# A change to a kernel

A Trainium2 kernel in Tile. Each change is traced through the code before it is run; then its result is given, and at the end why.

## The inputs

From the reference program:

~~~python
D_MODEL = 1024
BATCH = 1
SEQ = 1024
DEPTH = 2
N_A_LAYERS = DEPTH // 2
N_B_LAYERS = DEPTH - N_A_LAYERS
SSM_WIDTH = D_MODEL
GROUP = 16
N_GROUPS = SSM_WIDTH // GROUP
STATE = 64
DT_MIN = 1e-3
DT_MAX = 1e-1
N_HEADS = 16
HEAD_DIM = D_MODEL // N_HEADS
ATTN_WIDTH = N_HEADS * HEAD_DIM
Q_BLOCK = 128
EPS = 1e-6
kernel_name = "yoco_s5_fox_adaln_hybrid"
_drawn_inputs = setup_inputs
def setup_inputs(seed: int = 0) -> dict:
    key = jax.random.key(seed)
    ks = iter(jax.random.split(key, 40))
    f32 = jnp.float32
    def nrm(shape, scale):
        return scale * jax.random.normal(next(ks), shape, f32)
    D, E, G, P, NA, NB = D_MODEL, SSM_WIDTH, N_GROUPS, STATE, N_A_LAYERS, N_B_LAYERS
    AW, H = ATTN_WIDTH, N_HEADS
    inp = {}
    inp['x'] = nrm((BATCH, SEQ, D), 1.0)
    inp['c'] = nrm((BATCH, D), 1.0)
    inp['a_norm_g'] = 1.0 + nrm((NA, D), 0.02)
    inp['a_mod_w'] = nrm((NA, D, 3 * D), 0.5 * D ** -0.5)
    inp['a_mod_b'] = nrm((NA, 3 * D), 0.02)
    inp['a_w_in'] = nrm((NA, D, 2 * E), D ** -0.5)
    inp['a_log_dt'] = jax.random.uniform(next(ks), (NA, G), f32, math.log(DT_MIN), math.log(DT_MAX))
    inp['a_A_re'] = -0.5 + nrm((NA, G, P), 0.01)
    inp['a_A_im'] = math.pi * jnp.broadcast_to(jnp.arange(P, dtype=f32), (NA, G, P)) + nrm((NA, G, P), 0.01)
    inp['a_B_re'] = nrm((NA, G, P, GROUP), (2 * GROUP) ** -0.5)
    inp['a_B_im'] = nrm((NA, G, P, GROUP), (2 * GROUP) ** -0.5)
    inp['a_C_re'] = nrm((NA, G, GROUP, P), 0.5)
    inp['a_C_im'] = nrm((NA, G, GROUP, P), 0.5)
    inp['a_D'] = nrm((NA, E), 1.0)
    inp['a_w_glu'] = nrm((NA, E, E), E ** -0.5)
    inp['a_b_glu'] = nrm((NA, E), 0.02)
    inp['a_w_out'] = nrm((NA, E, D), E ** -0.5)
    inp['kv_norm_g'] = 1.0 + nrm((D,), 0.02)
    inp['kv_mod_w'] = nrm((D, 2 * D), 0.5 * D ** -0.5)
    inp['kv_mod_b'] = nrm((2 * D,), 0.02)
    inp['kv_w'] = nrm((D, 2 * AW + H), D ** -0.5)
    inp['kv_f_bias'] = jax.random.uniform(next(ks), (H,), f32, 1.0, 4.0)
    inp['k_norm_g'] = 1.0 + nrm((HEAD_DIM,), 0.02)
    inp['b_norm_g'] = 1.0 + nrm((NB, D), 0.02)
    inp['b_mod_w'] = nrm((NB, D, 3 * D), 0.5 * D ** -0.5)
    inp['b_mod_b'] = nrm((NB, 3 * D), 0.02)
    inp['b_w_in'] = nrm((NB, D, 2 * AW), D ** -0.5)
    inp['q_norm_g'] = 1.0 + nrm((NB, HEAD_DIM), 0.02)
    inp['b_w_out'] = nrm((NB, AW, D), AW ** -0.5)
    return inp
def setup_inputs(seed=0):
    import zlib
    import numpy as np
    out = dict(_drawn_inputs(seed))
    spreads = {}
    factors = {'a_norm_g': 8.0,
     'a_mod_b': 7.971,
     'a_A_re': 8.0,
     'a_b_glu': 8.0,
     'kv_norm_g': 8.0,
     'kv_mod_b': 8.0,
     'k_norm_g': 8.0,
     'b_norm_g': 8.0,
     'b_mod_b': 7.332,
     'q_norm_g': 8.0}
    for name, (base, spread) in spreads.items():
        noise = np.random.default_rng([zlib.crc32(name.encode()), seed]).standard_normal(out[name].shape)
        drawn = base * np.exp(spread * noise) if base else spread * noise
        out[name] = jnp.asarray(drawn.astype(out[name].dtype))
    for name, factor in factors.items():
        out[name] = (out[name] * factor).astype(out[name].dtype)
    return out
~~~

## The kernel

This version passes the check below. Parts that the changes do not touch are left out, as marked.

~~~python
import itertools
import math
from contextlib import ExitStack
import numpy as np
import concourse.bass as bass
import concourse.tile as tile
from concourse import mybir
from concourse.bass_utils import run_bass_kernel_spmd
from concourse.masks import make_identity
F32 = mybir.dt.float32
F32R = mybir.dt.float32r
BF16 = mybir.dt.bfloat16
AF = mybir.ActivationFunctionType
ALU = mybir.AluOpType
PSUM = bass.MemoryType.PSUM
DRAM = bass.MemoryType.DRAM
P = 128
D = 1024
KT = D // P
L = 1024
NG = 64
GC = 16
NS = 64
TC = 8
NCH = L // TC
NH = 16
HD = 64
HL = L // 2
EPS = 1e-6
BIG = 1e30
MAGIC = 12582912.0
LOOK = 2
U_FIRST = 4
GLU_MOD = 5
F_ROWS, Z_END = 2, 2
Z_FIRST, Z_STEP = 8, 2
ORDER = ((0, 0), (0, 1), (0, 2), (0, 3), (1, 0), (1, 1), (1, 2), (1, 3))
OUT_SEQ = ((0, 0), (1, 0), (0, 1), (1, 1), (2, 0), (2, 1), (3, 0), (3, 1),
           (4, 0), (5, 0), (6, 0), (7, 0), (6, 1), (7, 1), (4, 1), (5, 1))
PI_LO = 3.1415925
def trunk(tc, a, out):
    nc = tc.nc
    V, S, G, T, Q = nc.vector, nc.scalar, nc.gpsimd, nc.tensor, nc.sync
    top = ExitStack()
    with top:
        cst = top.enter_context(tc.tile_pool(name="cst", bufs=1))
        wpool = top.enter_context(tc.tile_pool(name="wpool", bufs=2))
        apool = top.enter_context(tc.tile_pool(name="apool", bufs=1))
        dram = top.enter_context(tc.tile_pool(name="dram", bufs=1, space=DRAM))
        pj = top.enter_context(tc.tile_pool(name="pj", bufs=2, space=PSUM))
        modx = ExitStack()
        modp = modx.enter_context(tc.tile_pool(name="modp", bufs=2, side="right"))
        def ctile(shape, nm, dt=F32):
            return cst.tile(shape, dt, name=nm, tag=nm)
# ... lines 55 to 63 left out
        c_b = modp.tile([P, D], F32, name="c_b", tag="c_b", bufs=1)
        Q.dma_start(out=c_b, in_=a["c"].broadcast_to([P, D]))
        Q.dma_start(out=vecs, in_=a["vecs"])
        vec, at0 = {}, 0
        for nm, w in (("a_g", 8), ("kv_g", 8), ("b_g", 8), ("b_glu", 8), ("kg", 1), ("qg", 1), ("modb", 64)):
            vec[nm] = vecs[:, at0:at0 + w]
            at0 += w
        fb_t = ctile([NH, 1], "fb_t")
        def weight_strip(src, shape, l_eng=None, pool=None):
            raw = (pool or wpool).tile(shape, F32, name="w_raw", tag="w_raw", bufs=2 if pool else 1)
            Q.dma_start(out=raw, in_=src)
            hi = wpool.tile(shape, F32R, name="w_hi", tag="w_hi")
            lo = wpool.tile(shape, F32R, name="w_lo", tag="w_lo")
            split(raw, hi, lo, None, l_eng)
            return hi, lo
        def copy_on(eng, o, i):
            if eng is S:
                S.activation(o, i, AF.Copy)
            elif eng is G:
                G.tensor_scalar(out=o, in0=i, scalar1=1.0, scalar2=0.0, op0=ALU.mult, op1=ALU.add)
            else:
                V.tensor_copy(out=o, in_=i)
        def split(x, hi, lo, h_eng=None, l_eng=None):
            copy_on(h_eng or S, hi, x)
            (l_eng or V).tensor_tensor(out=lo, in0=x, in1=hi.bitcast(F32), op=ALU.subtract)
        def act_tiles(more=0):
            return [[[apool.tile([P, HL + more * i], F32R, name=f"a{p}{k}_{i}", tag=f"a{p}{k}_{i}") for i in range(2)]
                     for k in range(KT)] for p in "HL"]
        def project_part(ps, w, act, half, ks, k0=0, k1=KT - 1):
            for k in ks:
                for n, (wt, at) in enumerate(((0, 0), (0, 1), (1, 0))):
                    T.matmul(ps, w[wt][:, k, :], act[at][k][half], start=(k == k0 and n == 0), stop=(k == k1 and n == 2))
        def project(w, act, half, nm):
            ps = pj.tile([P, HL], F32, name="pj_" + nm, tag="pj")
            project_part(ps, w, act, half, range(KT))
            return ps
        def project_late(w, act, nm):
            ps = [pj.tile([P, HL], F32, name=f"pj_{nm}{i}", tag="pj") for i in range(2)]
            for ks in (range(KT - 1), range(KT - 1, KT)):
                for i in range(2):
                    project_part(ps[i], w, act, i, ks)
            return ps
        S.activation(c_b, c_b, AF.Silu)
        mod = ctile([P, 64], "mod")
        def gemv(mw, n):
            V.tensor_tensor_reduce(out=mw, in0=mw, in1=c_b, scale=1.0, scalar=0.0,
                                   op0=ALU.mult, op1=ALU.add, accum_out=mod[:, n:n + 1])
        def modulate(n0, n1):
            for n in range(n0, n1):
                mw = mwp.tile([P, D], F32, name="modw", tag="modw")
                Q.dma_start(out=mw, in_=a["modw"][n])
                gemv(mw, n)
        def mod_bias(lo, hi, nm):
            t = ctile([P, hi - lo], nm)
            V.tensor_tensor(out=t, in0=mod[:, lo:hi], in1=vec["modb"][:, lo:hi], op=ALU.add)
            return t
        def mod_scale(lo, hi, g, nm):
            t = mod_bias(lo, hi, nm)
            V.scalar_tensor_tensor(out=t, in0=t, scalar=1.0, in1=g, op0=ALU.add, op1=ALU.mult)
            V.tensor_scalar(out=t, in0=t, scalar1=-0.5, scalar2=None, op0=ALU.mult)
            return t
        def neg2_rsqrt(v, r, ps, o):
            S.activation(v, ps, AF.Identity, bias=eps_t)
            S.activation(r, v, AF.Ln)
            S.activation(r, r, AF.Exp, scale=-0.5)
            V.tensor_tensor(out=v, in0=v, in1=r, op=ALU.mult)
            V.tensor_tensor(out=v, in0=v, in1=r, op=ALU.mult)
            V.scalar_tensor_tensor(out=o, in0=v, scalar=-3.0, in1=r, op0=ALU.add, op1=ALU.mult)
        def modulated(x, k, i, s, sh, act, pool=None, l_eng=None):
            sl = slice(HL * i, HL * i + HL)
            h = pool.tile([P, HL], F32, name="hmod", tag="hmod", bufs=2) if pool else x[k][:, sl]
            S.activation(act[0][k][i], x[k][:, sl], AF.Identity, scale=s[:, k:k + 1], bias=sh[:, k:k + 1])
            V.tensor_scalar(out=h, in0=x[k][:, sl], scalar1=s[:, k:k + 1], scalar2=sh[:, k:k + 1], op0=ALU.mult, op1=ALU.add)
            (l_eng or V).tensor_tensor(out=act[1][k][i], in0=h, in1=act[0][k][i].bitcast(F32), op=ALU.subtract)
        z_d = dram.tile([D, 2, HL], F32, name="z_d", tag="z_d")
        u_d = dram.tile([D, TC, NCH], F32, name="u_d", tag="u_d")
        y_d = dram.tile([KT, P, 8 * NCH], F32, name="y_d", tag="y_d")
        def y_rows(e):
            return y_d[e].rearrange("(i c) (g k) -> (c g) i k", c=GC, k=NCH)
        l0 = ExitStack()
        with l0:
            s5 = l0.enter_context(tc.tile_pool(name="s5", bufs=1, reuse_waits="tile"))
            x0x = ExitStack()
            xp = x0x.enter_context(tc.tile_pool(name="xp", bufs=1, reuse_waits="tile"))
            pj0 = x0x.enter_context(tc.tile_pool(name="pj0", bufs=1, space=PSUM, reuse_waits="tile"))
            tmp = x0x.enter_context(tc.tile_pool(name="s5tmp", bufs=1, reuse_waits="tile"))
            are = tmp.tile([P, NG], F32, name="are")
            aim = tmp.tile([P, NG], F32, name="aim")
            ldt = tmp.tile([NG, 1], F32, name="ldt")
# ... lines 153 to 156 left out
            def tt(o, x, y, op, eng=V):
                eng.tensor_tensor(out=o, in0=x, in1=y, op=op)
            def mul(o, x, y, eng=V):
                tt(o, x, y, ALU.mult, eng)
            def halves(nm, top_v, bot_v):
                t = s5.tile([P, 1], F32, name=nm, tag=nm)
                G.memset(t[0:64], top_v)
                G.memset(t[64:128], bot_v)
                return t
# ... lines 166 to 171 left out
            ebase = tmp.tile([P, NG], F32, name="ebase")
            G.memset(ebase, e32)
            def exp_exact(o, y, t, base):
                G.tensor_tensor(out=o, in0=base, in1=y, op=ALU.pow)
                V.tensor_scalar(out=t, in0=y, scalar1=ecorr, scalar2=1.0, op0=ALU.mult, op1=ALU.add)
                mul(o, o, t)
            dt1 = tmp.tile([NG, 1], F32, name="dt1")
            dt1t = tmp.tile([NG, 1], F32, name="dt1t")
            exp_exact(dt1, ldt, dt1t, ebase[0:NG, 0:1])
            ddt = tmp.tile([NG, NG], F32, name="ddt")
            V.tensor_scalar(out=ddt, in0=ident[0:NG, 0:NG], scalar1=dt1, scalar2=None, op0=ALU.mult)
            onest = tmp.tile([NG, P], F32, name="onest")
            G.memset(onest, 1.0)
            dps = pj0.tile([P, NG], F32, name="dps", tag="dps")
            T.matmul(dps[:, 0:NG], onest, ddt, start=True, stop=True)
            dt = tmp.tile([P, NG], F32, name="dt")
            V.tensor_copy(out=dt, in_=dps[:, 0:NG])
            t0 = tmp.tile([P, NG], F32, name="t0")
            mag = tmp.tile([P, NG], F32, name="mag")
            adt = tmp.tile([P, NG], F32, name="adt")
            adt1 = tmp.tile([P, NG], F32, name="adt1")
            mul(adt, are, dt)
            exp_exact(mag, adt, adt1, ebase)
            q2 = q2x = modp.tile([P, L], F32, name="q2x", tag="q2x", bufs=1)
            biz = ctile([P, KT], "biz")
            act = act_tiles(2)
            w01 = [None] * 2
            s_a, sc1, ga = (ctile([P, 8], nm) for nm in ("s_a", "sc1", "ga"))
            V.tensor_scalar(out=sc1, in0=vec["modb"][:, 8:16], scalar1=1.0, scalar2=None, op0=ALU.add)
            V.tensor_scalar(out=ga, in0=vec["a_g"], scalar1=-0.5, scalar2=None, op0=ALU.mult)
            u01 = [[pj0.tile([P, HL], F32, name=f"u{e}_{c}", tag=f"u{e}_{c}") for c in range(2)] for e in range(2)]
            def mod_tile(n):
                mw = xp.tile([P, D], F32, name="mwx", tag="mwx", bufs=4)
                d = Q.dma_start(out=mw, in_=a["modw"][n])
                gemv(mw, n)
                return d
            CH = ((0, 0, 512), (1, 0, 256), (1, 256, 514))
            TOK = (0, 512, 768)
            def in_part(ps, w, c, ks):
                i, c0, c1 = CH[c]
                for k in ks:
                    for n, (wt, at) in enumerate(((0, 0), (0, 1), (1, 0))):
                        T.matmul(ps[:, 0:c1 - c0], w[wt][:, k, :], act[at][k][i][:, c0:c1],
                                 start=(k == 0 and n == 0), stop=(k == KT - 1 and n == 2))
            wu = pj.tile([P, HL], F32, name="wu", tag="pj")
            for _ in range(18):
                T.matmul(wu[:, 0:P], onesm, onesm, start=True, stop=True)
            mps = [pj.tile([P, HL], F32, name=f"msx{i}", tag="pj") for i in range(2)]
            for k in range(KT):
                mod_tile(8 + k)
                xt = xp.tile([P, L], F32, name="xt", tag="xt", bufs=4)
                Q.dma_start(out=xt, in_=a["xT"][:, k, :])
                if k < 2:
                    w01[k] = weight_strip(a["a_w_in"][k], [P, KT, P])
                V.scalar_tensor_tensor(out=s_a[:, k:k + 1], in0=mod[:, 8 + k:9 + k], scalar=sc1[:, k:k + 1], in1=ga[:, k:k + 1],
                                       op0=ALU.add, op1=ALU.mult)
                for i in range(2):
                    hi, xs = act[0][k][i][:, 0:HL], xt[:, HL * i:HL * i + HL]
                    S.activation(hi, xs, AF.Copy, scale=s_a[:, k:k + 1])
                    last_lo = V.scalar_tensor_tensor(out=act[1][k][i][:, 0:HL], in0=xs, scalar=s_a[:, k:k + 1], in1=hi.bitcast(F32),
                                                     op0=ALU.mult, op1=ALU.subtract).ins
                sq = xp.tile([P, L], F32, name="sqx", tag="sqx", bufs=3)
                sq_end = S.activation(sq, xt, AF.Square).ins
                for i in range(2):
                    T.matmul(mps[i], onesm, sq[:, HL * i:HL * i + HL], start=(k == 0), stop=(k == KT - 1))
            for k in range(KT):
                for e in range(2):
                    for c in range(2):
                        in_part(u01[e][c], w01[e], c, (k,))
            for k in range(KT):
                last_mod = mod_tile(k)
                hi, b = act[0][k][1][:, HL:], vec["modb"][:, k:k + 1]
                m = mod[:, k:k + 1].broadcast_to([P, 2])
                S.activation(hi, m, AF.Identity, bias=b)
                V.scalar_tensor_tensor(out=act[1][k][1][:, HL:], in0=m, scalar=b, in1=hi.bitcast(F32),
                                       op0=ALU.add, op1=ALU.subtract)
            with tc.issue_after(sq_end):
                S.preload_act_table_set("natural_log_exp_and_others")
            vx = xp.tile([P, L], F32, name="vx")
            for i in range(2):
                sl = slice(HL * i, HL * i + HL)
                neg2_rsqrt(vx[:, sl], q2[:, sl], mps[i], q2[:, sl])
            def in_chunks(w, nm, bi, done=None, order=(2, 0, 1)):
                for c in order:
                    if done and c < 2:
                        ps = done[c]
                    else:
                        ps = pj.tile([P, HL], F32, name=f"{nm}_{c}", tag="pj")
                        in_part(ps, w, c, range(KT))
                    n = 512 if c == 0 else 256
                    if c == 2:
                        V.tensor_copy(out=bi, in_=ps[:, n:n + 1])
                    yield TOK[c], n, ps
            def u_strip(e, w=None, done=None):
                w = w or weight_strip(a["a_w_in"][e], [P, KT, P])
                ut = s5.tile([P, TC, NCH], F32, name="ut", tag="ut")
                bi = s5.tile([P, 1], F32, name="bi", tag="bi", bufs=3)
                ets = []
                for t0_, n, ps in in_chunks(w, f"u{e}", bi, done, (0, 1, 2) if e == 2 else (2, 0, 1)):
                    et = s5.tile([P, HL], F32, name="et", tag="et", bufs=3)
                    V.tensor_tensor(out=et[:, 0:n], in0=ps[:, 0:n], in1=q2[:, t0_:t0_ + n], op=ALU.mult)
                    ets.append((t0_, n, et))
                    while ets and (e != 2 or t0_ == TOK[2]):
                        a0, m, x = ets.pop(0)
                        S.activation(ut[:, :, a0 // TC:(a0 + m) // TC].rearrange("p j k -> p k j"),
                                     x[:, 0:m].rearrange("p (k j) -> p k j", j=TC), AF.Identity, bias=bi)
                Q.dma_start(out=u_d[P * e:P * e + P], in_=ut)
            def z_strips(*es):
                for e in es:
                    w = weight_strip(a["a_w_in"][8 + e], [P, KT, P], l_eng=V)
                    ez = [s5.tile([P, TC, 64], F32, name=f"ez{i}", tag="et", bufs=3) for i in range(2)]
                    for t0_, n, ps in in_chunks(w, f"z{e}", biz[:, e:e + 1]):
                        i, k0 = t0_ // HL, t0_ % HL // TC
                        S.activation(ez[i][:, :, k0:k0 + n // TC].rearrange("p j k -> p k j"),
                                     ps[:, 0:n].rearrange("p (k j) -> p k j", j=TC), AF.Copy)
                        if k0 == 0:
                            Q.dma_start(out=z_d[P * e:P * e + P, i], in_=ez[i].rearrange("p j k -> p (j k)"))
            for e in range(U_FIRST):
                if e < 2:
                    u_strip(e, w01[e], u01[e])
                else:
                    u_strip(e)
            gate = ExitStack()
            gate.enter_context(tc.issue_after(last_lo))
            th = tmp.tile([P, 8, NG], F32, name="th")
            mul(th[:, 0], aim, dt)
            for i in range(1, 8):
                S.activation(th[:, i], th[:, 0], AF.Copy, scale=float(4 << i))
            ta, tb = (tmp.tile([P, 8, NG], F32, name=f"ang{i}") for i in range(2))
            V.tensor_scalar(out=ta, in0=th, scalar1=1.0 / (2 * math.pi), scalar2=MAGIC, op0=ALU.mult, op1=ALU.add)
            V.tensor_scalar(out=ta, in0=ta, scalar1=MAGIC, scalar2=None, op0=ALU.subtract)
            c1 = 6.28125
            c2 = float(np.float32(np.round((2 * math.pi - c1) * 2 ** 22) / 2 ** 22))
# ... lines 305 to 310 left out
            S.activation(sn, th[:, 0], AF.Sin)
            S.activation(cs, tb[:, 0], AF.Sin, scale=-1.0, bias=hpi)
            turn = ta
            S.activation(turn[:, 1:], th[:, 1:], AF.Copy, scale=1.0 / (2 * math.pi))
            turn = [turn[:, i + 1].unsqueeze(2) for i in range(7)]
            ylo = s5.tile([P, NG, 16], F32, name="ylo", tag="ylo")
            xhi = s5.tile([P, NG, 8], F32, name="xhi", tag="xhi")
# ... lines 318 to 324 left out
            def st(nm, w=NG):
                return s5.tile([P, w], F32, name=nm, tag=nm)
            pwr = s5.tile([P, NG, 9], F32, name="pwr")
            pwi = s5.tile([P, NG, 9], F32, name="pwi")
            mul(pwr[:, :, 1], mag, cs)
            mul(pwi[:, :, 1], mag, sn)
            def cmul(orr, oi, xr, xi, yr, yi, u, w, eng=V):
                mul(u, xr, yr, eng)
                mul(w, xi, yi, eng)
                tt(orr, u, w, ALU.subtract, eng)
                mul(u, xr, yi, eng)
                mul(w, xi, yr, eng)
                tt(oi, u, w, ALU.add, eng)
            pu = tmp.tile([P, NG, 8], F32, name="pu")
            pw = tmp.tile([P, NG, 8], F32, name="pw")
            minb = [s5.tile([P, 8, 8, GC], F32, name="minb0")]
# ... lines 341 to 347 left out
            rvr = s5.tile([P, NG, 7], F32, name="rvr")
            rvi = s5.tile([P, NG, 7], F32, name="rvi")
# ... lines 350 to 356 left out
            den = tmp.tile([P, NG], F32, name="den")
            cr = tmp.tile([P, NG], F32, name="cr")
            ci = tmp.tile([P, NG], F32, name="ci")
            nr = tmp.tile([P, NG], F32, name="nr")
# ... lines 361 to 363 left out
            V.reciprocal(out=den, in_=den)
            V.tensor_scalar(out=nr, in0=pwr[:, :, 1], scalar1=-1.0, scalar2=None, op0=ALU.add)
            mul(cr, nr, are)
            mul(t0, pwi[:, :, 1], aim)
# ... lines 368 to 370 left out
            mul(t0, nr, aim)
            tt(ci, ci, t0, ALU.subtract)
            mul(ci, ci, den)
            bb = s5.tile([P, NG, GC], F32, name="bb", tag="bb")
            bbs = s5.tile([P, NG, GC], F32, name="bbs", tag="bbs")
            x1m = s5.tile([P, NG, GC], F32, name="x1m", tag="x1m")
            x2m = s5.tile([P, NG, GC], F32, name="x2m", tag="x2m")
            with tc.issue_after(last_mod.ins):
                for o, i0, i1 in ((bb, "B_re", "B_im"), (bbs, "B_im", "B_re"), (x1m, "C_re", "C_im"), (x2m, "C_im", "C_re")):
                    Q.dma_start(out=o[0:64], in_=a[i0])
# ... lines 381 to 386 left out
            for gs in (slice(0, 32), slice(32, 64)):
# ... lines 388 to 392 left out
                mul(bbs[:, gs], bbs[:, gs], crb)
                tt(bbs[:, gs], bbs[:, gs], pb, ALU.subtract)
            dsk = s5.tile([GC, NG], F32, name="dsk")
            Q.dma_start(out=fb_t, in_=a["f_bias"])
            Q.dma_start(out=dsk, in_=a["D"])
            x0x.close()
            s5ps = l0.enter_context(tc.tile_pool(name="s5ps", bufs=1, space=PSUM, reuse_waits="tile"))
            sbm = l0.enter_context(tc.tile_pool(name="sbm", bufs=2, reuse_waits="tile"))
            sb = l0.enter_context(tc.tile_pool(name="sb", bufs=2, reuse_waits="tile"))
            minb.append(sbm.tile([P, 8, 8, GC], F32, name="minb1", tag="minb1", bufs=1))
            G.memset(minb[1], 0.0)
            def s5_tables(e):
                cT, sT = (sb.tile([P, 8, NCH], F32, name=nm, tag=nm) for nm in ("cT", "sT"))
                n8 = slice(8 * e, 8 * e + 8)
                sh = [P, 8, 8, 16]
                tt(sT.rearrange("p g (x y) -> p g x y", y=16), xhi[:, n8].unsqueeze(3).broadcast_to(sh),
                   ylo[:, n8].unsqueeze(2).broadcast_to(sh), ALU.add)
                V.tensor_scalar(out=cT, in0=sT, scalar1=MAGIC, scalar2=-MAGIC, op0=ALU.add, op1=ALU.add)
                tt(sT, sT, cT, ALU.subtract)
                S.activation(cT, sT, AF.Abs)
                S.activation(cT, cT, AF.Sin, scale=-2 * PI_LO, bias=hpi)
                S.activation(sT, sT, AF.Sin, scale=tpi)
                return cT, sT
            def s5_matrices(e):
                kev = sbm.tile([GC, 8, 8, GC], F32, name="kev", tag="kev", bufs=1)
                moa = sbm.tile([P, 8, 9, GC], F32, name="moa", tag="moa")
                min_ = sbm.tile([P, 8, P], F32, name="min_", tag="min_", bufs=1)
                ga_ = slice(8 * e, 8 * e + 8)
                dd = sbm.tile([GC, 8, GC], F32, name="dd", tag="dd")
                shd = [GC, 8, GC]
                mul(dd, dsk[:, ga_].unsqueeze(2).broadcast_to(shd), ident[0:GC, 0:GC].unsqueeze(1).broadcast_to(shd))
                for hb in range(2):
                    g0 = 8 * e + 4 * hb
                    gs = slice(g0, g0 + 4)
                    ls = slice(4 * hb, 4 * hb + 4)
                    wm = sbm.tile([P, 4, GC, TC], F32, name="wm", tag="wm", bufs=1)
                    tm = sbm.tile([P, 4, GC, TC], F32, name="tm", tag="tm", bufs=1)
# ... lines 430 to 436 left out
                    tm2 = sbm.tile([P, 4, 8, GC], F32, name="tm2", tag="tm", bufs=1)
# ... lines 438 to 441 left out
                    ps = s5ps.tile([P, 4, P], F32, name="pin", tag="pk", bufs=2)
# ... lines 443 to 445 left out
                    pk = s5ps.tile([P, 4, P], F32, name="pk", tag="pk", bufs=2)
# ... lines 447 to 455 left out
            def swap_halves(o, x, q=S):
                for hh in range(2):
                    q.dma_start(out=o[64 * hh:64 * hh + 64], in_=x[64 - 64 * hh:128 - 64 * hh])
            def s5_run(e, mats, tabs):
                moa, min_, mi = mats
                cT, sT = tabs
                uu = sb.tile([P, 8, NCH], F32, name="uu", tag="uu")
                loaded.append(Q.dma_start(out=uu, in_=u_d[P * e:P * e + P].rearrange("(g c) j k -> (c j) g k", c=GC)).ins)
                def big(nm, bufs=1):
                    return sb.tile([P, 8, NCH], F32, name=nm, tag=nm, bufs=bufs)
                v1, v2 = big("v1"), big("v2")
                for hb in range(2):
                    vp_ = s5ps.tile([P, 4, P], F32, name="vps", tag="vps", bufs=2)
# ... lines 469 to 484 left out
                mul(sT, sT, r3)
                tt(cT, cT, sT, ALU.subtract)
                yb = big("r1", 2)
                for hb in range(2):
                    py = s5ps.tile([P, 4, P], F32, name="py", tag="py", bufs=2)
# ... lines 490 to 495 left out
            mats, tabs, loaded = {}, {}, []
            for o in ("T0 T1 M0 U4 R0 M1 U5 R1 T2 T3 M2 U6 R2 M3 U7 Z0 R3 T4 T5 M4 Z1 R4 M5 Z2 R5 T6 T7 M6 Z3 R6 M7 Z4 R7 Z5 Z67").split():
                e = int(o[1])
                if o[0] == "U":
                    u_strip(e)
                elif o[0] == "Z":
                    z_strips(*map(int, o[1:]))
                elif o[0] == "T":
                    with tc.high_priority():
                        tabs[e] = s5_tables(e)
                elif o[0] == "M":
                    with tc.high_priority():
                        mats[e] = s5_matrices(e)
                else:
                    with tc.high_priority():
                        s5_run(e, mats.pop(e), tabs.pop(e))
            def part(t, i):
                return t[:, :, 64 * i:64 * i + 64]
            def jk(t):
                return t.rearrange("p (j k) -> p j k", j=TC)
            def kj(t):
                return t.rearrange("p (k j) -> p j k", j=TC)
            def split_part(y, k, i):
                S.activation(jk(act[0][k][i]), part(y, i), AF.Copy)
                V.tensor_tensor(out=jk(act[1][k][i]), in0=part(y, i), in1=jk(act[0][k][i].bitcast(F32)), op=ALU.subtract)
            act = act_tiles()
            yls = []
            for k in range(KT):
                pool, tag = ((s5, "bb"), (s5, "bbs"), (s5, "x1m"), (s5, "x2m"), (sbm, "kev"), (s5, "ut"), (sb, "uu"), (sb, "uu"))[k]
                yls.append(pool.tile([P, TC, NCH], F32, name=f"yl{k}", tag=tag, bufs=2 if tag == "uu" else 1))
                with tc.issue_after(loaded[-1]):
                    last_y = Q.dma_start(out=yls[k], in_=y_rows(k)).ins
            for i in range(2):
                for k in range(KT - 1):
                    split_part(yls[k], k, i)
            for i in range(2):
                split_part(yls[KT - 1], KT - 1, i)
            wg = [weight_strip(a["a_w_glu"][e], [P, KT, P], V) for e in range(2)]
            psg = project_late(wg[0], act, "g0_")
        x1_d = dram.tile([D, L], F32, name="x1_d", tag="x1_d")
        mwp = modx.enter_context(tc.tile_pool(name="mwp", bufs=2, side="right", reuse_waits="tile"))
        lx = ExitStack()
        xnp = lx.enter_context(tc.tile_pool(name="xnp", bufs=1, side="right", reuse_waits="tile"))
        x1 = [xnp.tile([P, L], F32, name=f"x1_{k}", tag=f"x1_{k}") for k in range(KT)]
        l0b = ExitStack()
        wvx = ExitStack()
        with l0b:
            ypx = ExitStack()
            yp = ypx.enter_context(tc.tile_pool(name="yp", bufs=1, reuse_waits="tile"))
            wk = l0b.enter_context(tc.tile_pool(name="wk", bufs=2, side="right", reuse_waits="tile"))
            yd = {}
            q2p = yp.tile([P, 2, TC, 64], F32, name="q2p")
            S.activation(q2p, q2x.rearrange("p (h k j) -> p h j k", h=2, j=TC), AF.Copy)
            yt = [yp.tile([P, TC, NCH], F32, name=f"yt{k}", tag=f"yt{k}") for k in range(KT)]
            for e, i in [(e, i) for e in range(KT - 2) for i in range(2)] + [(e, i) for i in range(2) for e in (KT - 2, KT - 1)]:
                if i == 0 and e >= 2:
                    wg.append(weight_strip(a["a_w_glu"][e], [P, KT, P], V, wk))
                sl = slice(HL * i, HL * i + HL)
                zt = wk.tile([P, HL], F32, name="zt2", tag="zt2")
                zs = wk.tile([P, HL], F32, name="zs", tag="zs")
                sg = wk.tile([P, HL], F32, name="sg", tag="sg")
                with tc.issue_after(last_y):
                    Q.dma_start(out=zt, in_=z_d[P * e:P * e + P, i])
                    if i == 0:
                        yd[e] = Q.dma_start(out=yt[e], in_=y_rows(e)).ins
                    elif e < GLU_MOD:
                        with tc.issue_after(yd[e]):
                            modulate(16 + 3 * e, 19 + 3 * e)
                V.tensor_tensor(out=jk(zt), in0=jk(zt), in1=q2p[:, i], op=ALU.mult)
                S.activation(zs, zt, AF.Sigmoid, bias=biz[:, e:e + 1])
                V.scalar_tensor_tensor(out=zs, in0=zt, scalar=biz[:, e:e + 1], in1=zs, op0=ALU.add, op1=ALU.mult)
                ps = project(wg[e], act, i, f"g{e}_{i}") if e else psg[i]
                S.activation(sg, ps, AF.Sigmoid, bias=vec["b_glu"][:, e:e + 1])
                V.tensor_tensor(out=zs, in0=sg, in1=zs, op=ALU.mult)
                V.tensor_tensor(out=part(yt[e], i), in0=part(yt[e], i), in1=jk(zs), op=ALU.mult)
            act = act_tiles()
            for i in range(2):
                for k in range(KT):
                    split_part(yt[k], k, i)
            ypx.close()
            wv = wvx.enter_context(tc.tile_pool(name="wv", bufs=2, reuse_waits="tile"))
            psa = top.enter_context(tc.tile_pool(name="psa", bufs=3, space=PSUM, side="right", reuse_waits="tile"))
            psb = top.enter_context(tc.tile_pool(name="psb", bufs=3, space=PSUM, side="right", reuse_waits="tile"))
            gate_a = mod_bias(16, 24, "gate_a")
            held, acc, seen = {}, [None] * 2, [0, 0]
            for e, i in OUT_SEQ:
                sl = slice(HL * i, HL * i + HL)
                if e not in held:
                    if len(held) == 2:
                        del held[min(held, key=lambda n: held[n][0])]
                    held[e] = (len(seen) + sum(seen), weight_strip(a["a_w_out"][e], [P, KT, P], V, wk))
                xr = wk.tile([P, HL], F32, name="xr", tag="zt2")
                xd = Q.dma_start(out=xr, in_=a["xT"][:, e, sl]).ins
                n = 16 + 3 * GLU_MOD + sum(seen) - 1
                if sum(seen) and n < 40:
                    with tc.issue_after(xd):
                        modulate(n, n + 1)
                ps = project(held[e][1], act, i, f"o{e}_{i}")
                V.scalar_tensor_tensor(out=kj(x1[e][:, sl]), in0=jk(ps), scalar=gate_a[:, e:e + 1], in1=kj(xr),
                                       op0=ALU.mult, op1=ALU.add)
                Q.dma_start(out=x1_d[P * e:P * e + P, sl], in_=x1[e][:, sl])
                sq = wk.tile([P, HL], F32, name="sq1", tag="sg" if seen[i] else "zs" if i else "acc", bufs=1 if seen[i] == 0 and i == 0 else 2)
                sq_end = S.activation(sq, x1[e][:, sl], AF.Square).ins
                if seen[i] == 0:
                    acc[i] = sq
                elif seen[i] < KT - 1:
                    G.tensor_tensor(out=acc[i], in0=acc[i], in1=sq, op=ALU.add)
                else:
                    if i == 0:
                        with tc.issue_after(sq_end):
                            S.preload_act_table_set("natural_log_exp_and_others")
                    mps = pj.tile([P, HL], F32, name=f"ms1_{i}", tag="pj")
                    T.matmul(mps, onesm, acc[i], start=True, stop=False)
                    T.matmul(mps, onesm, sq, start=False, stop=True)
                    v, r = wk.tile([P, HL], F32, name="rv1", tag="zs"), wk.tile([P, HL], F32, name="rr1", tag="sg")
                    neg2_rsqrt(v, r, mps, q2[:, sl])
                seen[i] += 1
        v_d = dram.tile([L, NH, 2 * HD], F32, name="v_d", tag="v_d")
        k_d = dram.tile([2, D, L], F32, name="k_d", tag="k_d")
        q_d = dram.tile([2, D, L], F32, name="q_d", tag="q_d")
        f_d = dram.tile([NH, L], F32, name="f_d", tag="f_d")
        l1a = ExitStack()
        with l1a:
            hp = l1a.enter_context(tc.tile_pool(name="hp", bufs=2, reuse_waits="tile"))
            nhalf = hp.tile([P, 4], F32, name="nhalf", tag="nhalf", bufs=1)
            G.memset(nhalf, -0.5)
            s_kv = mod_scale(32, 40, vec["kv_g"], "s_kv")
            sh_kv = mod_bias(24, 32, "sh_kv")
            act = act_tiles()
            for i in range(2):
                sl = slice(HL * i, HL * i + HL)
                for k in range(KT):
                    (G if k % 2 else V).tensor_tensor(out=x1[k][:, sl], in0=x1[k][:, sl], in1=q2[:, sl], op=ALU.mult)
                    modulated(x1, k, i, s_kv, sh_kv, act, xnp, G if k % 3 == 1 else V)
            wide_dma, last_kl, last_nt = [], [], []
            def wide(src, f_src=None):
                raw = wv.tile([P, KT, 256], F32, name="wvr", tag="wvr", bufs=1)
                wide_dma.append(Q.dma_start(out=raw, in_=src).ins)
                wh = wv.tile([P, KT, 256 + NH], F32R, name="wvh", tag="wvh")
                wl = wv.tile([P, KT, 256 + NH], F32R, name="wvl", tag="wvl")
                S.activation(wh[:, :, 0:256], raw, AF.Copy)
                V.tensor_tensor(out=wl[:, :, 0:256], in0=raw, in1=wh[:, :, 0:256].bitcast(F32), op=ALU.subtract)
                if f_src is not None:
                    rf = wv.tile([P, KT, NH], F32, name="rf", tag="rf", bufs=1)
                    Q.dma_start(out=rf, in_=f_src)
                    split(rf, wh[:, :, 256:], wl[:, :, 256:], V, V)
                return wh, wl
            def token_tile(w, t, nv=256):
                wh, wl = w
                ps = psa.tile([P, 512], F32, name="tkps", tag="psa")
                i, c0 = t // 4, P * (t % 4)
                n = 0
                for k in range(KT):
                    hh, ll = act[0][k][i][:, c0:c0 + P], act[1][k][i][:, c0:c0 + P]
                    for at, wt in ((hh, wh), (hh, wl), (ll, wh)):
                        T.matmul(ps[:, 0:nv], at, wt[:, k, 0:nv], start=(n == 0), stop=(n == 3 * KT - 1))
                        n += 1
                return ps
            flog = wv.tile([P, KT, NH], F32, name="flog", tag="flog", bufs=1)
            def v_tile(qd, w, t):
                nv = 256 + (NH if qd == 0 else 0)
                ps = token_tile(w, t, nv)
                vt = wv.tile([P, 4, 2, HD], F32R, name="vt", tag="vt")
                pv = ps[:, 0:256].rearrange("p (h d) -> p h d", d=HD)
                S.activation(vt[:, :, 0, :], pv, AF.Copy)
                V.tensor_tensor(out=vt[:, :, 1, :], in0=pv, in1=vt[:, :, 0, :].bitcast(F32), op=ALU.subtract)
                if qd == 0:
                    V.tensor_copy(out=flog[:, t, :], in_=ps[:, 256:nv])
                Q.dma_start(out=v_d[P * t:P * t + P, 4 * qd:4 * qd + 4, :], in_=vt.rearrange("p h a d -> p h (a d)").bitcast(F32))
            def qk_tile(w, t):
                ps = token_tile(w, t)
                sq = hp.tile([P, 4, HD], F32, name="hsq", tag="hsq")
                ms = hp.tile([P, 4], F32, name="hms", tag="hms", bufs=3)
                pv = ps[:, 0:256].rearrange("p (h d) -> p h d", d=HD)
                S.activation(sq, pv, AF.Square)
                V.tensor_reduce(out=ms, in_=sq, op=ALU.add, axis=mybir.AxisListType.X)
                G.tensor_scalar(out=ms, in0=ms, scalar1=1.0 / HD, scalar2=EPS, op0=ALU.mult, op1=ALU.add)
                G.tensor_tensor(out=ms, in0=ms, in1=nhalf, op=ALU.pow)
                nt = hp.tile([P, 4, HD], F32, name="hnt", tag="hnt", bufs=5)
                last_nt.append(V.tensor_tensor(out=nt, in0=pv, in1=ms.unsqueeze(2).broadcast_to([P, 4, HD]), op=ALU.mult).ins)
                return nt
            def qk_half(nts, gain, pr0, i, dst):
                for pp in range(2):
                    tr = psb.tile([P, 4, P], F32, name="trps", tag="psb")
# ... lines 680 to 682 left out
                    kh = hp.tile([P, HL], F32R, name="kh", tag="kh")
                    kl = hp.tile([P, HL], F32R, name="kl", tag="kl")
# ... lines 685 to 689 left out
            def forget_gates():
                last = 0.0
                for i in range(2):
                    ft = hp.tile([NH, HL], F32, name="ft", tag="kh")
                    fa = hp.tile([NH, HL], F32, name="fa", tag="kl")
                    ps = psb.tile([P, 512], F32, name="fps", tag="psb")
# ... lines 696 to 708 left out
            for j, job in enumerate(("v0", "v2", "k0", "k2", "q0", "q2")):
                kind, n0 = job[0], int(job[1])
                if job == "q0":
# ... lines 712 to 722 left out
                    at0 = top.enter_context(tc.tile_pool(name="at0", bufs=2, side="right", reuse_waits="tile"))
                    o_t = [at0.tile([P, L], F32, name=f"o_t{e}", tag=f"o_t{e}", bufs=1) for e in range(2)]
# ... lines 725 to 744 left out
        op = top.enter_context(tc.tile_pool(name="op", bufs=1, reuse_waits="tile"))
        o_t += [op.tile([P, L], F32, name=f"o_t{e}", tag=f"o_t{e}") for e in range(2, KT)]
        at_ = top.enter_context(tc.tile_pool(name="at", bufs=2, reuse_waits="tile"))
        msk = at0.tile([P, P], BF16, name="msk", tag="msk", bufs=1)
        G.memset(msk, 0.0)
        G.affine_select(out=msk, in_=msk, compare_op=ALU.is_ge, fill=BIG, base=0, pattern=[[-1, P]], channel_multiplier=1)
        idb = at0.tile([P, P], BF16, name="idb", tag="idb", bufs=1)
        V.tensor_copy(out=idb, in_=ident)
        def head(n):
            kk = at0.tile([P, 2, L], F32R, name="kk", tag="kk")
            for r in range(2):
                G.dma_start(out=kk[HD * r:HD * r + HD], in_=k_d[:, HD * n:HD * n + HD, :].rearrange("a d t -> d a t"))
            qs = at0.tile([P, L], F32R, name="qs", tag="qs")
            for r in range(2):
                G.dma_start(out=qs[HD * r:HD * r + HD], in_=q_d[r, HD * n:HD * n + HD, :])
            vhl = at0.tile([P, KT, P], F32R, name="vhl", tag="vhl")
            G.dma_start(out=vhl, in_=v_d[:, n, :].rearrange("(t p) f -> p t f", p=P))
            fb = at0.tile([P, L], F32, name="fb", tag="fb")
            Q.dma_start(out=fb, in_=f_d[n:n + 1, :].broadcast_to([P, L]))
            return kk, qs, vhl, fb
        def z_strips_b():
            w = weight_strip(a["b_wz"][0], [P, KT, P], l_eng=G)
            for p in range(KT):
                w1 = weight_strip(a["b_wz"][p + 1], [P, KT, P], l_eng=G) if p + 1 < KT else None
                for i in range(2):
                    sl = slice(HL * i, HL * i + HL)
                    ps = pj.tile([P, HL], F32, name=f"zb{p}_{i}", tag="pj")
# ... lines 772 to 777 left out
        def scores(hd, c):
            kk, qs, vhl, fb = hd
            prs = []
            for qi in range(2):
# ... lines 782 to 784 left out
                pr = (at0 if c < 2 else at_).tile([P, 256 * c + 256], F32, name="pr", tag=f"pr{c}")
                mx = None
                cut = nk if nk <= 512 else max(nk - 512, 512) if nk != 640 else 384
                for lo, hi in ((0, cut), (cut, nk))[:2 if nk > 512 else 1]:
# ... lines 789 to 791 left out
                    sp = psb.tile([P, 512], F32, name="sp", tag="psb")
# ... lines 793 to 796 left out
                    m0, mx = mx, at0.tile([P, 1], F32, name="mx", tag="mx", bufs=8)
                    V.tensor_tensor_reduce(out=pr[:, lo:hi], in0=sp[:, 0:w_], in1=fb[:, lo:hi], scale=1.0,
                                           scalar=3e38 if m0 is None else m0, op0=ALU.add, op1=ALU.min, accum_out=mx)
                sm = at0.tile([P, 1], F32, name="sm", tag="sm", bufs=8)
# ... lines 801 to 806 left out
        def values(n, hd, c, prs):
# ... lines 808 to 812 left out
            ov = pj.tile([P, 256], F32, name="ov", tag="pj")
            for b0 in range(0, nb, 4):
                b1 = min(b0 + 4, nb)
                pth = at_.tile([P, 4, 256], F32R, name="pth", tag="pth")
                ptl = at_.tile([P, 4, 256], F32R, name="ptl", tag="ptl")
# ... lines 818 to 820 left out
                for qi in range(2):
                    m = min(b1, 2 * c + qi + 1) - b0
                    tp = psa.tile([P, 4, P], F32, name="tp", tag="psa")
# ... lines 824 to 832 left out
            ob = at_.tile([P, 256], F32, name="ob", tag="ob")
            S.activation(ob[hs], ov[os_], AF.Copy)
            if (p, c // 2) not in ocs:
                ocs[p, c // 2] = at_.tile([P, HL], F32, name="oc", tag="oc", bufs=3)
# ... lines 837 to 844 left out
        def ahead(j):
            n, c = steps[j]
            for m in (n, n + 1):
                if m < NH and m not in hds:
                    hds[m] = head(m)
            return scores(hds[n], c)
        wf, parked, act2, done = {}, {}, [], set((k, 0) for k in range(KT - 2))
        def split_o(k, i):
            split(o_t[k][:, HL * i:HL * i + HL], act2[0][k][i], act2[1][k][i])
        def residual(e, i, park=False):
            xr = at_.tile([P, HL], F32, name="xr2", tag="park" if park else "oc", bufs=2 if park else 3)
            Q.dma_start(out=xr, in_=x1_d[P * e:P * e + P, HL * i:HL * i + HL])
            return xr
        def gated(ps, e, xr):
            V.scalar_tensor_tensor(out=xr, in0=ps, scalar=gate_b[:, e:e + 1], in1=xr, op0=ALU.mult, op1=ALU.add)
        def final(ps, e, i):
            xr = parked.pop((e, i)) if (e, i) in parked else residual(e, i)
            gated(ps, e, xr)
            Q.dma_start(out=out[P * e:P * e + P, HL * i:HL * i + HL], in_=xr)
        def f_tile(e, i, pool=None):
            return (pool or pj).tile([P, HL], F32, name=f"f{e}_{i}", tag="psb" if pool else "pj")
        def wf_(e):
            if e not in wf:
                wf[e] = weight_strip(a["b_w_out"][e], [P, KT, P], G if e < 2 else V)
            return wf[e]
# ... lines 870 to 897 left out
        def some_fill(m):
            for _ in range(m):
                next(fill, None)
# ... lines 901 to 923 left out
        ps = f_tile(0, 1)
# ... lines 925 to 931 left out
def pack(inp):
    f = {k: np.asarray(v) for k, v in inp.items()}
    def strips(w, n=P):
        m = w.shape[1]
        return w.reshape(KT, P, m // n, n).transpose(2, 1, 0, 3)
    def cols(v):
        return v.reshape(-1, P).T
# ... lines 939 to 945 left out
    d = dict(
# ... lines 947 to 952 left out
        f_bias=f["kv_f_bias"].reshape(NH, 1),
# ... lines 954 to 956 left out
        D=f["a_D"].reshape(NG, GC).T,
        a_w_in=strips(f["a_w_in"][0]), a_w_glu=strips(f["a_w_glu"][0]), a_w_out=strips(f["a_w_out"][0]),
# ... lines 959 to 964 left out
def kernel(**inputs):
    import concourse.bacc as bacc
    arrays = pack(inputs)
    nc = bacc.Bacc("TRN2", target_bir_lowering=False, num_devices=1)
    aps = {k: nc.dram_tensor(k, v.shape, mybir.dt.from_np(v.dtype), kind="ExternalInput").ap() for k, v in arrays.items()}
    out = nc.dram_tensor("out_0_dram", (D, L), F32, kind="ExternalOutput").ap()
    with tile.TileContext(nc, schedule_with_timeline_sim=True) as tc:
        trunk(tc, aps, out)
    r = run_bass_kernel_spmd(nc, [arrays], core_ids=[0])
    return np.ascontiguousarray(np.asarray(r.results[0]["out_0_dram"]).T).reshape(1, L, D)
~~~

## The check

Each version is built for the chip and then run in the instruction-level simulator with its race detector on. The run must end, and the outputs must be finite and agree with the reference within bounds. A version can fail by a data race, a semaphore race, a deadlock, NaN or inf, wrong values, a read of memory that it has not written, or a refusal by the build. The simulator fills memory that was never written with NaN and refuses most reads of bytes that still belong to an earlier tile. Tile gives a tile its slot at its first write; tiles of one tag take their slots in the order in which the code first writes them, while other ready work may be reordered; a deadlock over slots is found when the kernel is built. The race detector takes semaphore waits and drains, with what follows from them, as order. Queue order serves between TensorE's matmuls and transposes, except in the row-tile case below; on another engine it does not order a compute instruction's write after an earlier compute instruction's read, whatever the distance. It also counts as data races, when nothing orders them, two engines on one PSUM bank and 32-partition quadrant, reads included; two matmuls from different row tiles of one tiling mode into one bank and quadrant; and two Pool instructions in which different Q7 cores both read or both write the same 16 partitions, the cores being counted from each operand's start partition. A wait on an engine's compute instruction covers its earlier compute instructions. Most reads of SBUF or PSUM bytes last written under another tensor's name are refused, padding included.

## Change 1, to the kernel above

~~~diff
--- before.py
+++ after.py
@@ -228,8 +228,8 @@
                 for i in range(2):
                     hi, xs = act[0][k][i][:, 0:HL], xt[:, HL * i:HL * i + HL]
                     S.activation(hi, xs, AF.Copy, scale=s_a[:, k:k + 1])
-                    last_lo = V.scalar_tensor_tensor(out=act[1][k][i][:, 0:HL], in0=xs, scalar=s_a[:, k:k + 1], in1=hi.bitcast(F32),
-                                                     op0=ALU.mult, op1=ALU.subtract).ins
+                    V.scalar_tensor_tensor(out=act[1][k][i][:, 0:HL], in0=xs, scalar=s_a[:, k:k + 1], in1=hi.bitcast(F32),
+                                           op0=ALU.mult, op1=ALU.subtract)
                 sq = xp.tile([P, L], F32, name="sqx", tag="sqx", bufs=3)
                 sq_end = S.activation(sq, xt, AF.Square).ins
                 for i in range(2):
@@ -238,13 +238,14 @@
                 for e in range(2):
                     for c in range(2):
                         in_part(u01[e][c], w01[e], c, (k,))
+            w2 = weight_strip(a["a_w_in"][2], [P, KT, P])
             for k in range(KT):
                 last_mod = mod_tile(k)
                 hi, b = act[0][k][1][:, HL:], vec["modb"][:, k:k + 1]
                 m = mod[:, k:k + 1].broadcast_to([P, 2])
                 S.activation(hi, m, AF.Identity, bias=b)
-                V.scalar_tensor_tensor(out=act[1][k][1][:, HL:], in0=m, scalar=b, in1=hi.bitcast(F32),
-                                       op0=ALU.add, op1=ALU.subtract)
+                last_lo = V.scalar_tensor_tensor(out=act[1][k][1][:, HL:], in0=m, scalar=b, in1=hi.bitcast(F32),
+                                                 op0=ALU.add, op1=ALU.subtract).ins
             with tc.issue_after(sq_end):
                 S.preload_act_table_set("natural_log_exp_and_others")
             vx = xp.tile([P, L], F32, name="vx")
@@ -262,24 +263,32 @@
                     if c == 2:
                         V.tensor_copy(out=bi, in_=ps[:, n:n + 1])
                     yield TOK[c], n, ps
-            def u_strip(e, w=None, done=None):
+            def u_norm(ps, t0_, n):
+                et = s5.tile([P, HL], F32, name="et", tag="et", bufs=4)
+                V.tensor_tensor(out=et[:, 0:n], in0=ps[:, 0:n], in1=q2[:, t0_:t0_ + n], op=ALU.mult)
+                return et
+            def u_out(ut, et, t0_, n, bi):
+                S.activation(ut[:, :, t0_ // TC:(t0_ + n) // TC].rearrange("p j k -> p k j"),
+                             et[:, 0:n].rearrange("p (k j) -> p k j", j=TC), AF.Identity, bias=bi)
+            def u_strip(e, w=None, done=None, ets=None):
                 w = w or weight_strip(a["a_w_in"][e], [P, KT, P])
                 ut = s5.tile([P, TC, NCH], F32, name="ut", tag="ut")
                 bi = s5.tile([P, 1], F32, name="bi", tag="bi", bufs=3)
-                ets = []
-                for t0_, n, ps in in_chunks(w, f"u{e}", bi, done, (0, 1, 2) if e == 2 else (2, 0, 1)):
-                    et = s5.tile([P, HL], F32, name="et", tag="et", bufs=3)
-                    V.tensor_tensor(out=et[:, 0:n], in0=ps[:, 0:n], in1=q2[:, t0_:t0_ + n], op=ALU.mult)
-                    ets.append((t0_, n, et))
-                    while ets and (e != 2 or t0_ == TOK[2]):
-                        a0, m, x = ets.pop(0)
-                        S.activation(ut[:, :, a0 // TC:(a0 + m) // TC].rearrange("p j k -> p k j"),
-                                     x[:, 0:m].rearrange("p (k j) -> p k j", j=TC), AF.Identity, bias=bi)
+                for t0_, n, ps in in_chunks(w, f"u{e}", bi, done, (2,) if ets else (2, 0, 1)):
+                    u_out(ut, u_norm(ps, t0_, n), t0_, n, bi)
+                for x in ets or ():
+                    u_out(ut, *x, bi)
                 Q.dma_start(out=u_d[P * e:P * e + P], in_=ut)
+            u2 = []
+            for c in range(2):
+                ps = pj.tile([P, HL], F32, name=f"u2_{c}", tag="pj")
+                in_part(ps, w2, c, range(KT))
+                n = 512 - 256 * c
+                u2.append((u_norm(ps, TOK[c], n), TOK[c], n))
             def z_strips(*es):
                 for e in es:
                     w = weight_strip(a["a_w_in"][8 + e], [P, KT, P], l_eng=V)
-                    ez = [s5.tile([P, TC, 64], F32, name=f"ez{i}", tag="et", bufs=3) for i in range(2)]
+                    ez = [s5.tile([P, TC, 64], F32, name=f"ez{i}", tag="et", bufs=4) for i in range(2)]
                     for t0_, n, ps in in_chunks(w, f"z{e}", biz[:, e:e + 1]):
                         i, k0 = t0_ // HL, t0_ % HL // TC
                         S.activation(ez[i][:, :, k0:k0 + n // TC].rearrange("p j k -> p k j"),
@@ -289,6 +298,8 @@
             for e in range(U_FIRST):
                 if e < 2:
                     u_strip(e, w01[e], u01[e])
+                elif e == 2:
+                    u_strip(e, w2, None, u2)
                 else:
                     u_strip(e)
             gate = ExitStack()
@@ -393,8 +404,9 @@
                 mul(bbs[:, gs], bbs[:, gs], crb)
                 tt(bbs[:, gs], bbs[:, gs], pb, ALU.subtract)
             dsk = s5.tile([GC, NG], F32, name="dsk")
-            Q.dma_start(out=fb_t, in_=a["f_bias"])
-            Q.dma_start(out=dsk, in_=a["D"])
+            with tc.issue_after(last_mod.ins):
+                Q.dma_start(out=fb_t, in_=a["f_bias"])
+                Q.dma_start(out=dsk, in_=a["D"])
             x0x.close()
             s5ps = l0.enter_context(tc.tile_pool(name="s5ps", bufs=1, space=PSUM, reuse_waits="tile"))
             sbm = l0.enter_context(tc.tile_pool(name="sbm", bufs=2, reuse_waits="tile"))
~~~

### Trace

1. The hunks, in the diff's order.
 - (a) `last_lo` no longer names the low-part write in the first k loop.
 - (b) `w2 = weight_strip(a["a_w_in"][2], [P, KT, P])` is added after the `u01` matmuls and before the `mod_tile(k)` loop. It touches wpool tags `w_raw`, `w_hi` and `w_lo`. `last_lo` is now the two-column low write of that loop.
 - (c) `u_norm` and `u_out` are split out of `u_strip`, and tag `et` goes from 3 to 4 buffers. `u_strip` gains `ets`. A new block writes two `pj` tiles, `u2_0` and `u2_1`, from `w2`, before any `u_strip` call.
 - (d) `ez` uses the `et` tag with bufs=4.
 - (e) The loop calls `u_strip(e, w2, None, u2)` for e = 2.
 - (f) The loads of `fb_t` and `dsk` go under `issue_after(last_mod.ins)`.

2. Hunk (a) and the new `last_lo`. Its only printed use is `gate.enter_context(tc.issue_after(last_lo))`, which comes after both loops in the code. Could the edge point forward? No: `last_lo` is assigned at k = 7 of the second loop, and the gate opens after the `U_FIRST` loop. The edge concerns instructions on the same engine, V, and runs from earlier to later code. Nothing circular arises here by itself.

3. Slots for `w2`. `wpool` has bufs=2, and `w_hi` and `w_lo` name no bufs of their own, so each has two slots. `w_raw` has one. In the first loop, k = 0 makes `w01[0]` and k = 1 makes `w01[1]`, so slots 0 and 1 of both tags are taken. `w2` is the third tile of `w_hi` and of `w_lo`, and its first write needs one of the earlier tiles to be released. `w_raw` is free once the two operations of the `split` for `w01[1]` have read it.

4. When is `w01[0]` released? A release depends on every accessor of the tile, so all readers in the code count. The `in_part(u01[e][c], w01[e], c, (k,))` loop covers `range(2)` for c, that is chunks 0 and 1 only. Chunk 2 (`CH[2] = (1, 256, 514)`) is not there. The later call `u_strip(0, w01[0], u01[0])` enters `in_chunks` with order (2, 0, 1). At c = 2 the test `if done and c < 2` is false, so the else branch runs: `ps = pj.tile(...)`, then `in_part(ps, w, c, range(KT))` with w = `w01[0]`. That is 24 matmuls reading `w01[0]` high and low. So `w01[0]` stays live until the `u0_2` matmuls are finished. In the same way `w01[1]` stays live until those of `u1_2`.

5. Can `u0_2` run before `w2` exists? It needs a `pj` slot, and `pj` has bufs=2. The tiles of tag `pj`, in the order in which the code first writes them:
 - `wu`, then `msx0` and `msx1`;
 - after the change, `u2_0` and `u2_1` from the new block;
 - then `u0_2` (c = 2 of e = 0), and `u1_2`.

 The first write of `u2_0` is the matmul `in_part(ps, w2, 0, range(KT))`, whose weights are `w2[0]` and `w2[1]`. Tiles of one tag are first written in code order, so `u0_2` cannot be first written before `u2_0` and `u2_1` are.

6. Closing the chain:
 - `u2_0` waits for the high and low parts of `w2`;
 - those wait for a slot that `w01[0]` or `w01[1]` gives up;
 - `w01[0]` is given up after the `u0_2` matmuls, and `w01[1]` after those of `u1_2`;
 - `u0_2` and `u1_2` take their `pj` slots only after `u2_0` and `u2_1`.

 Each element needs the next, and the last needs the first. Could a second way out exist, such as a spare buffer? `w_hi` and `w_lo` each have two slots and both are held; no other pool is passed in, since `weight_strip` is called without `pool`. Could the reordering of ready work break it? Ready work may move, but `u0_2` is held by the order of its own tag, and the `w2` split is not ready. The circle holds on every schedule.

7. The code before the change, as a check on the reading. There `u_strip(0)` and `u_strip(1)` come before the `weight_strip` of e = 2, so the `pj` order was `msx0`, `msx1`, `u0_2`, `u1_2`, `u2_0`, and so on. `w01[0]` had its last reader at `u0_2`, whose slot comes free once `neg2_rsqrt` has read `msx0`. The third weight strip could then take slot 0. The change reverses exactly this order.

8. The rest of (c). The columns of `u2` are 512 and 256 wide at `TOK` 0 and 512, and n = 512 - 256·c gives 512 and 256, matching `CH`. `u_norm` reads `q2` after `neg2_rsqrt` writes it in the code. In `u_strip(2, w2, None, u2)` the order is `(2,)`: `bi` is written from `ps[:, 256:257]`, which is column 512 of `act[..][k][1]`, the modulation column, before `u_out` uses it for all three pieces. Token coverage is 0..511, 512..767 and 768..1023. The values would be right if the instructions could run.

9. Hunk (d) and the `et` count. `u2` holds two `et` slots until `u_strip(2)`, while e = 0 and e = 1 rotate through the other two. Tile order in `et`: two from `u2`, then three each from e = 0 and e = 1. The fifth tile (the third of e = 0) needs a slot; tile 3 or 4, released by its `u_out`, can give one up without waiting for `u2`. The growth is 2048 bytes per partition, which is small, and the total cannot be formed from the printed lines.

10. Hunk (f). `last_mod` is the DMA of `mod_tile(7)` on Q, earlier in the code than the two loads. Nothing in that loop's DMAs needs `fb_t` or `dsk`, so the edge is plain order on one queue and closes no circle.

11. Weighing. Data races and wrong values are not reached, because the circle of steps 3 to 6 is certain on every schedule and concerns slots, which are settled while the kernel is built. The forecast is a deadlock: the `w2` strip waits for `w01` slots whose last readers stand behind `w2`'s own `pj` tiles.

Verdict before the run: it deadlocks (chance of passing: 4 in 100).

### Result

The version deadlocked.

~~~text
DeadlockException: Deadlock detected!
Tile w_raw_656 (needed by I-657, InstDMACopy from kernel.py::74) is waiting for a slot of tag 'w_raw' (without tag= or offset=, a tile's tag is its name) of pool 'wpool' (bufs=1); all of that tag's slots are held by w_raw_432.
Tile w_hi_434 (needed by I-436, InstActivation from kernel.py::81) is waiting for a slot of tag 'w_hi' (without tag= or offset=, a tile's tag is its name) of pool 'wpool' (bufs=2); all of that tag's slots are held by w_hi_219, w_hi_239.
Tile dd_1354 (needed by I-1355, InstTensorTensor from kernel.py::158) is waiting for a slot of tag 'dd' (without tag= or offset=, a tile's tag is its name) of pool 'sbm' (bufs=2); all of that tag's slots are held by dd_1123, dd_908.
Tile moa_1352 (needed by I-1363, InstActivation from kernel.py::450) is waiting for a slot of tag 'moa' (without tag= or offset=, a tile's tag is its name) of pool 'sbm' (bufs=2); all of that tag's slots are held by moa_1121, moa_906.
Tile wm_934 (needed by I-936, InstActivation from kernel.py::443) is waiting for a slot of tag 'wm' (without tag= or offset=, a tile's tag is its name) of pool 'sbm' (bufs=1); all of that tag's slots are held by wm_910.
Tile tm2_940 (needed by I-943, InstTensorTensor from kernel.py::158) is waiting for a slot of tag 'tm' of pool 'sbm' (bufs=1); all of that tag's slots are held by tm_935.
Tile sT_1336 (needed by I-1337, InstTensorTensor from kernel.py::158) is waiting for a slot of tag 'sT' (without tag= or offset=, a tile's tag is its name) of pool 'sb' (bufs=2); all of that tag's slots are held by sT_890, sT_898.
If the tiles on a line above must be live at the same time, raise bufs= for their tag or give some of them another tag.
  line 983, in kernel: with tile.TileContext(nc, schedule_with_timeline_sim=True) as tc:
~~~

## Trying a fix

Steps 3 to 6 found it: `w_hi_434` is the high part of `w2`, held off by `w_hi_219` and `w_hi_239`, the two `w01` strips; `w_raw_432` is its raw tile. `w2` needs slots outside tag `w_hi`; the spent `xt` slots have the same size.

~~~diff
--- before.py
+++ after.py
@@ -239,5 +239,8 @@
                     for c in range(2):
                         in_part(u01[e][c], w01[e], c, (k,))
-            w2 = weight_strip(a["a_w_in"][2], [P, KT, P])
+            w2_raw = wpool.tile([P, KT, P], F32, name="w_raw", tag="w_raw", bufs=1)
+            Q.dma_start(out=w2_raw, in_=a["a_w_in"][2])
+            w2 = [xp.tile([P, KT, P], F32R, name=f"w2_{h}", tag="xt", bufs=4) for h in range(2)]
+            split(w2_raw, w2[0], w2[1])
             for k in range(KT):
                 last_mod = mod_tile(k)
~~~

The four `xt` slots depend only on readers in the first k loop, so `w2` no longer waits for `u0_2` or `u1_2`. Both parts take 4096 bytes per partition, as `xt` does, and their last reader precedes `x0x.close()`. The patch adds no space; the change's fourth `et` buffer still adds 2048 bytes. The left-out lines and the moved gate could hide another circle, but the printed order of `pj`, `et` and `w_raw` closes none. Chance of passing: 85 in 100.

The patched version passed the check.

The pass bears out the cause and shows that the added `et` buffer fits. The patch cures the fault and keeps the early `w2` and `u2` work. It gives up some freedom: the `w2` split now waits for `xt` slots. "`w2` needs slots outside tag `w_hi`" is too strong: a third slot in `w_hi` and `w_lo` would break the circle too, at 8192 more bytes per partition. The patched version was not run on a chip.

## Why change 1 failed

The deciding rule is Tile's: tiles of one tag are first written in code order, and a slot comes back only after the tile's last accessor, here for `w01` a reader. Before the change, `u_strip(0, …)` and `u_strip(1, …)` stood ahead of the third strip, so their chunk 2 matmuls took `pj` slots and gave up `w01` without waiting for `w2`.

On a chip. The build stops while the instructions are being ordered, so no program exists and nothing reaches a chip.

The trace in hindsight. The forecast was right, and steps 3 to 6 decided it. The message names the `w_hi` tag and its two holders; the order within `pj` follows from the code and the rule on first writes. The result settles the doubt in step 6, whether a second way out existed: none did. The `et` slots of step 9 and the loads under `issue_after` of step 10 are in the patched version too, which leaves those lines alone and passed.

To carry over. When a strip or tile is loaded earlier than before, count the slots of its tag and find the last reader of each tile that holds one. If every slot is held, and each holder has a reader that must wait for a slot of another tag behind tiles whose first write or release needs the moved tile, the build deadlocks.
